# A change to a kernel

A Trainium2 kernel in raw Bass. Each change is traced through the code before it is run; then its result is given, and at the end why.

## The inputs

From the reference program:

~~~python
D_MODEL = 1024
BATCH = 1
SEQ = 256
DEPTH = 1
DEC_BATCH = 8
DEC_SEQ = 16
PAST_LEN = 128
CHUNK = 64
D_MIX = D_MODEL
D_MLSTM = D_MIX // 2
H_M = 4
DH_M = D_MLSTM // H_M
D_ATT = D_MIX - D_MLSTM
H_A = 8
DH_A = D_ATT // H_A
H_IDX = 8
D_IDX = 64
TOPK_MAX = 256
N_BUCKETS = 32
MAX_DIST = 128
N_KEYS = 128
N_EXPERTS = N_KEYS * N_KEYS
PEER_HEADS = 8
D_PKEY = 256
PEER_TOPK = 16
PEER_BLOCK = 128
EPS = 1e-6
IN_SIZES = (D_MLSTM, D_MLSTM, D_MLSTM, D_MLSTM, H_M, H_M,
            D_ATT, D_ATT, D_ATT, H_IDX * D_IDX, D_IDX, H_IDX)
D_IN = sum(IN_SIZES)
kernel_name = 'hybrid_mlstm_dsa_peer_stream_step'
_drawn_inputs = setup_inputs
def setup_inputs(seed: int = 0) -> dict:
    key = jax.random.key(seed)
    ks = jax.random.split(key, 24)
    f32 = jnp.float32
    def nrm(k, shape, s):
        return jax.random.normal(k, shape, f32) * s
    return {
        'x_prompt': nrm(ks[0], (BATCH, SEQ, D_MODEL), 1.0),
        'x_sample': nrm(ks[1], (DEC_BATCH, DEC_SEQ, D_MODEL), 1.0),
        'cache_k': nrm(ks[2], (DEPTH, DEC_BATCH, PAST_LEN, H_A, DH_A), 1.0),
        'cache_v': nrm(ks[3], (DEPTH, DEC_BATCH, PAST_LEN, H_A, DH_A), 1.0),
        'cache_kidx': nrm(ks[4], (DEPTH, DEC_BATCH, PAST_LEN, D_IDX), 1.0),
        'state_C': nrm(ks[5], (DEPTH, DEC_BATCH, H_M, DH_M, DH_M), 0.3),
        'state_n': nrm(ks[6], (DEPTH, DEC_BATCH, H_M, DH_M), 0.3),
        'state_m': nrm(ks[7], (DEPTH, DEC_BATCH, H_M), 0.5),
        'norm_mix': 1.0 + nrm(ks[8], (DEPTH, D_MODEL), 0.02),
        'w_in': nrm(ks[9], (DEPTH, D_MODEL, D_IN), D_MODEL ** -0.5),
        'b_igate': nrm(ks[10], (DEPTH, H_M), 0.1),
        'b_fgate': jnp.linspace(3.0, 6.0, H_M, dtype=f32)[None, :] + nrm(ks[11], (DEPTH, H_M), 0.1),
        'g_headnorm': 1.0 + nrm(ks[12], (DEPTH, D_MLSTM), 0.02),
        'w_out': nrm(ks[13], (DEPTH, D_MIX, D_MODEL), D_MIX ** -0.5),
        'norm_ffn': 1.0 + nrm(ks[14], (DEPTH, D_MODEL), 0.02),
        'w_peer_q': nrm(ks[15], (DEPTH, D_MODEL, PEER_HEADS * D_PKEY), D_MODEL ** -0.5),
        'peer_subkeys': nrm(ks[16], (DEPTH, PEER_HEADS, 2, N_KEYS, D_PKEY // 2), (D_PKEY // 2) ** -0.5),
        'peer_u': nrm(ks[17], (DEPTH, N_EXPERTS, D_MODEL), D_MODEL ** -0.5),
        'peer_v': nrm(ks[18], (DEPTH, N_EXPERTS, D_MODEL), 0.5),
        'rel_bias': nrm(ks[19], (N_BUCKETS, H_A), 0.5),
        'norm_final': 1.0 + nrm(ks[20], (D_MODEL,), 0.02),
    }
def setup_inputs(seed=0):
    import zlib
    import numpy as np
    out = dict(_drawn_inputs(seed))
    spreads = {}
    factors = {}
    for name, (base, spread) in spreads.items():
        noise = np.random.default_rng([zlib.crc32(name.encode()), seed]).standard_normal(out[name].shape)
        drawn = base * np.exp(spread * noise) if base else spread * noise
        out[name] = jnp.asarray(drawn.astype(out[name].dtype))
    for name, factor in factors.items():
        out[name] = (out[name] * factor).astype(out[name].dtype)
    return out
~~~

## The kernel

This version passes the check below. Parts that the changes do not touch are left out, as marked.

~~~python
from contextlib import ExitStack
import concourse.bass as bass
from concourse import mybir
F32 = mybir.dt.float32
U32 = mybir.dt.uint32
ALU = mybir.AluOpType
ACT = mybir.ActivationFunctionType
AX = mybir.AxisListType
P = 128
DM = 1024
KC = DM // P
NT = 3
T = NT * P
PROMPT = 256
HM, DH = 4, 128
HA, DA = 8, 64
JP = HA // 2
NB, LS = 8, 16
PAST = 128
LK = PAST + LS
DX = DH + 1
TOPK_P, TOPK_S = 64, 36
NSUB = 128
HC = 16
PK = 16
HK = 8 * PK
EPS = 1e-6
NEG = -1e30
TAKEN = -3e38
WS = 144
SLOTS = 8
HALF = SLOTS // 2
ROUNDS = HK // SLOTS
LATE = 2
BANKS = 6
ORDER = (2, 0, 1)
def head_steps():
    return [("G", 0), ("aq", 0), ("G", 1), ("ST", 0), ("aq", 1), ("NUM", 0), ("aq", 2), ("CN", 0), ("aq", 3),
            ("G", 2), ("ST", 1), ("ak", 0), ("NUM", 1), ("ak", 1), ("CN", 1), ("ak", 2),
            ("G", 3), ("ST", 2), ("ak", 3), ("NUM", 2), ("av", 0), ("CN", 2), ("av", 1),
            ("ST", 3), ("av", 2), ("NUM", 3), ("iq", 0), ("CN", 3), ("iq", 1), ("iq", 2), ("iq", 3)]
def psum_plan():
    plan = []
    def add(eng, *names):
        plan.extend((n, eng) for n in names)
# ... lines 46 to 54 left out
    add("A", "winter")
    add("V", "decay", "mkt0", "mkt1", "mkt2")
    for what, k in head_steps():
        add("A" if what == "ak" else "V", *([f"CN{k}{i}" for i in range(3)] if what == "CN" else [f"{what}{k}"]))
    add("A", "hmT0", "hmT1", "hmT2")
    add("V", "wht", "ri0", "ri1", "ri2", "isc")
    add("A", *[f"rp0{j}" for j in range(JP)])
    add("A", *[f"rp1{j}" for j in range(JP)])
    first, *others = ORDER
    add("V", f"ya{first}0", f"ya{first}1", "lg0", "lg1", "lg2", *[f"lp0{j}" for j in range(JP)])
    add("V", f"ya{others[0]}0", f"ya{others[0]}1")
    add("A", "pTp0", "pTp1", "pTn0", "pTn1", "pp00", "pp01")
    add("V", *[f"lp1{j}" for j in range(JP)], "oS0", "oS1", "op00", "op01", f"ya{others[1]}0", f"ya{others[1]}1")
    add("A", "pp10", "pp11", "pp12", "pp13")
    add("V", "op10", "op11")
    ys = [f"y{t}{i}" for t in ORDER for i in range(2)]
    add("V", *ys[:4])
    add("A", f"hnT{first}0", f"hnT{first}1", "qs0", "qs1")
    add("V", f"sc{first}0", f"sc{first}1", *ys[4:])
    add("A", "qs2", "qs3")
    for t in others:
        add("A", f"hnT{t}0", f"hnT{t}1")
    for what, *k in sum(query_steps(), []):
        add("A" if what == "qq" else "V", what + "".join(map(str, k)))
    return plan
def query_steps():
    a, b = ORDER[1:]
    steps = [[("qq", 0), ("qq", 1), ("sc", ORDER[0], 2), ("sc", ORDER[0], 3)] + [("qq", i) for i in range(2, 8)],
             [("qq", 8), ("qq", 9)],
             [("qq", 10), ("qq", 11), ("sc", a, 0)], [("qq", 12), ("qq", 13), ("sc", a, 1)],
             [("qq", 14), ("qq", 15)], [], [("sc", a, 2), ("sc", a, 3)], [], [], [],
             [("sc", b, 0), ("sc", b, 1)], [], [], [], [("sc", b, 2), ("sc", b, 3)]]
    return steps + [[]] * (ROUNDS - len(steps))
def routing_steps():
    steps = [("pairs", ORDER[0], 4), ("experts", 1, 4, 4)]
    for n, t in enumerate(ORDER[1:]):
        steps += [("subkeys", t, 0), ("subkeys", t, 1), ("pairs", t, 0), ("experts", 2 + 2 * n, 0, 4),
                  ("subkeys", t, 2), ("subkeys", t, 3), ("pairs", t, 4), ("experts", 3 + 2 * n, 4, 4)]
    assert len(steps) == ROUNDS + LATE
    return steps
PARTS = [(t, h0, 4) for t in ORDER for h0 in (0, 4)]
def const_columns():
    at, out = 0, {}
    for name, n in (("ident", P), ("tri", 512), ("adm", 512), ("blk", NB), ("tm", LS), ("iota", PK),
# ... lines 99 to 102 left out
def encoder_kernel(nc, d):
# ... lines 104 to 106 left out
    CC, NCONST = const_columns()
    with ExitStack() as ctx:
        arena = ctx.enter_context(nc.sbuf_tensor("arena", [P, 52992], F32))
        ps = ctx.enter_context(nc.psum_tensor("ps", [P, 8, 512], F32))
        def sem(name):
            return ctx.enter_context(nc.semaphore(name))
        def at(lo, *shape, parts=P, p0=0):
            n = 1
            for s in shape:
                n *= s
            assert lo + n <= 52992
            v = arena[p0:p0 + parts, lo:lo + n]
            names = "abcd"[:len(shape)]
            if len(shape) > 1:
                v = v.rearrange(f"p ({' '.join(names)}) -> p {' '.join(names)}",
                                **{c: s for c, s in zip(names[1:], shape[1:])})
            return v
# ... lines 124 to 128 left out
        XR, XN, MIX, RING, CONST = 0, 3072, 6144, 9216, 21504
# ... lines 130 to 133 left out
        R_R, R_LF, R_TMP, R_MT, R_MP, R_G, R_WIN, R_WK = row
        AB = 29384
# ... lines 136 to 143 left out
        KT = at(RING + 1152, JP, NB, LK)
        V = at(RING + 5760, NB, 512)
# ... lines 146 to 158 left out
        FOLD = con["fold"]
        HB = FOLD
# ... lines 161 to 191 left out
        iqT = at(AB + 2560, JP, PROMPT)
        ikT2 = at(AB + 3584, T)
        av = at(AB + 3968, NT, 512)
        qbd = at(AB + 5504, JP, NB, 2, LS)
        qibd = at(AB + 6528, JP, NB, 2, LS)
        MB = AB + 7552
        mqT = at(MB, HM, T)
# ... lines 199 to 208 left out
        CT = at(MB + 11158, HM, NB, DX)
        CP = at(MB + 15286, HM, DX)
        xs = at(MB + 6668, NT, DM)
        kbd = at(MB, JP, 2, PROMPT)
        ikbd = at(MB + 2048, 2, PROMPT)
        TB = at(MB + 2560, HA, 384)
        biasS = at(MB + 5632, LK)
        rel = at(MB + 5776, NB, LK)
        L = rel
# ... lines 218 to 220 left out
        pnf = at(MB + 7696, NB * LK)
        pTp = at(MB + 8848, NB, P)
        pTn = at(MB + 9872, NB, P)
        LP = [Lp0, at(MB + 10896, HA, PROMPT)]
        pTb = at(MB + 12944, 2, HA, P)
        subk_at = [con["tri"], hs_lo]
        assert hs_lo + 8 * NSUB <= o - 72
        subk = [at(a, 8, NSUB) for a in subk_at]
        hn = at(AB, NT, DM)
        qsT = at(AB + 3072, HC, P)
        qqT = at(AB + 5120, HC, PROMPT)
        PB = AB + 9216
        sw = at(PB, 4, NSUB)
        cand = at(PB + 512, 4, PK, PK)
        candf = at(PB + 512, 4, PK * PK)
        cand2 = at(PB + 1536, 4, PK * PK)
        oneh = at(PB + 512, 8, PK, PK)
        SM = PB + 2560
        o = SM
        svals = at(o, HC, PK)
        sidx = at(o + 256, HC, PK).bitcast(U32)
        sidxf = at(o + 512, 8, 2, PK)
        tops = at(o + 768, 8, PK)
# ... lines 244 to 252 left out
        aslot = at(o + 2560, SLOTS)
        gslot = at(o + 2568, SLOTS)
        wslot_e = at(o + 2576, SLOTS)
        isl = [at(o + 2584 + HALF * g, HALF).bitcast(U32) for g in range(2)]
        pad = at(o + 2592, 1 + SLOTS)
        diag = at(o + 2608, SLOTS, P)
        o += 2608 + SLOTS * P
        assert o <= wslot_at[3]
        assert wslot_at[4] + 4096 <= 52992
        slot_at = [MIX, FOLD] + [RING + 2 * DM * i for i in range(6)]
        slot_after = ["y11"] * 4 + ["qq3"] * 2 + ["qq7"] * 2
        slots = [at(a, 2 * DM) for a in slot_at]
        filled_s = sem("psum_filled")
        read_v = sem("psum_read_by_vector")
        read_a = sem("psum_read_by_scalar")
        x_in = [sem(f"x_in_{t}") for t in range(NT)]
        con_in = sem("constants_in")
        fold_in = sem("fold_in")
        spread_in = sem("spread_in")
# ... lines 272 to 278 left out
        wlow_in = sem("output_weights_of_mlstm_in")
        whigh_in = sem("output_weights_of_attention_in")
        gffn_in = sem("ffn_gains_in")
        subk_in = sem("subkeys_in")
        bvec_out = sem("bias_vector_out")
        tb_in = sem("bias_table_in")
# ... lines 285 to 299 left out
        qd_ok = sem("stream_queries")
# ... lines 301 to 330 left out
        def n_read(name, eng):
            return sum(e == eng for _, e in plan[:index[name] + 1])
        def filled(eng, name):
            eng.wait_ge(filled_s, index[name] + 1)
        def was_read(eng, name):
            e = plan[index[name]][1]
            eng.wait_ge(read_v if e == "V" else read_a, n_read(name, e))
        def bank(name):
            return ps[:, index[name] % BANKS, :]
# ... lines 340 to 345 left out
        def _(sp):
            def load_w(c):
                k = chunk_slot[c]
                if c == 0:
                    src = d["w_small"]
                elif c < 9:
                    src = d["w_in"][c - 1]
                else:
                    src = d["w_pq"][c - 11]
                sp.dma_start(w_small if c == 0 else wslot[k], src).then_inc(w_in[k], 16)
            for t in range(NT):
                sp.dma_start(xr[:, t, :], d["x"][P * t:P * t + P, :]).then_inc(x_in[t], 16)
# ... lines 358 to 369 left out
            sp.dma_start(kiT2[:, :, 0:PAST], d["cache_kidx"]).then_inc(kidx_in, 16)
            for j in range(JP):
                sp.dma_start(KT[:, j, :, 0:PAST], d["cache_k"][:, j]).then_inc(cache_in, 16)
            sp.wait_ge(cn_ok, HM)
# ... lines 374 to 381 left out
            sp.dma_start(TB, bass.AP(d["scratch"].tensor, 127, [[511, P], [512 * P, HA], [1, 384]])).then_inc(tb_in, 16)
            sp.dma_start(gffn, d["g_ffn"].partition_broadcast(P)).then_inc(gffn_in, 16)
            sp.dma_start(gfin, d["g_fin"].partition_broadcast(P)).then_inc(gffn_in, 16)
            filled(sp, "hmT2")
            sp.dma_start(at(FOLD, 1024), d["spreads"][:, 0:1024]).then_inc(fold_in, 16)
            sp.dma_start(at(FOLD + 1024, 1024), d["spreads"][:, 1024:2048]).then_inc(spread_in, 16)
            sp.dma_start(at(XN, 4, 512), d["w_out"][0][:, 0:4]).then_inc(wlow_in, 16)
            sp.dma_start(at(XN + 2048, 2, 512), d["w_out"][1][:, 0:2]).then_inc(wlow_in, 16)
            sp.dma_start(at(51928, 2, 512), d["w_out"][1][:, 2:4]).then_inc(wlow_in, 16)
            sp.dma_start(V, d["cache_v"]).then_inc(cache_in, 16)
            was_read(sp, "ak3")
            sp.dma_start(d["new_kidx"], ikT2[0:DA, :]).then_inc(out_s, 16)
            sp.dma_start(d["new_k"], akT).then_inc(out_s, 16)
            sp.dma_start(d["new_v"], av).then_inc(out_s, 16)
            filled(sp, "lg2")
            sp.wait_ge(out_s, 64)
            for i in range(2):
                sp.dma_start(at(RING + 2048 * i, 4, 512), d["w_out"][i][:, 4:8]).then_inc(whigh_in, 16)
            filled(sp, "oS1")
            load_w(11)
            load_w(12)
            filled(sp, "op11")
            for k in range(2):
                sp.dma_start(subk[k], d["subkeys"][:, 8 * k:8 * k + 8]).then_inc(subk_in, 16)
            load_w(13)
            load_w(14)
            for n, t in enumerate(ORDER):
                sp.wait_ge(y_ok, n + 1)
                sp.dma_start(d["y"][P * t:P * t + P, :], xr[:, t, :]).then_inc(out_s, 16)
            sp.wait_ge(out_s, 16 * (4 + NT))
        @block.gpsimd
        def _(pool):
            chain = [0]
# ... lines 415 to 447 left out
            nc.gpsimd.tensor_copy(kiT2[:, :, PAST:LK],
                                  ikT2[:, PROMPT:T].rearrange("p (b t) -> p b t", b=NB)).then_inc(kt_ok, 1)
            pool.wait_ge(cache_in, 16 * JP)
            nc.gpsimd.tensor_copy(KT[:, :, :, PAST:LK],
                                  akT[:, :, PROMPT:T].rearrange("p j (b t) -> p j b t", b=NB)).then_inc(kt_ok, 1)
            pool.wait_ge(kt_ok, 2)
            for e in range(2):
# ... lines 455 to 457 left out
                pool.wait_ge(kbd_ok, e + 1)
            def gather(n, t, i, first):
                done = n * ROUNDS + i
                for g in range(2):
# ... lines 462 to 488 left out
        def _(act):
# ... lines 490 to 501 left out
            act.activation(st[:, 4:7], st[:, 0:3], ACT.Sqrt).then_inc(sq1, 1)
            def read(name, out, func=ACT.Copy, src=None, **kw):
                filled(act, name)
                act.activation(out, src, func, **kw).then_inc(read_a, 1)
# ... lines 506 to 572 left out
            def turned(t):
                for i in range(2):
                    read(f"hnT{t}{i}", xnT[:, 4 * i:4 * i + 4, P * t:P * t + P], ACT.Copy,
                         bank(f"hnT{t}{i}").rearrange("p (c t) -> p c t", c=4))
            def stream_queries(c):
                read(f"qs{c}", qsT[:, 4 * c:4 * c + 4, :], ACT.Copy, bank(f"qs{c}").rearrange("p (g t) -> p g t", g=4))
            def gate_exp(part):
                t, h0, n = PARTS[part]
                act.wait_ge(sm_in, 4 + part)
                act.activation(gates[:, t, h0:h0 + n], gates[:, t, h0:h0 + n], ACT.Exp).then_inc(sm_ex, 1)
            act.wait_ge(ss1, 2 + HM)
            act.activation(st[:, 4:5], st[:, 0:1], ACT.Sqrt).then_inc(sq1, 1)
            turned(ORDER[0])
            stream_queries(0)
            stream_queries(1)
            act.wait_ge(ss1, 3 + HM)
            act.activation(st[:, 5:7], st[:, 1:3], ACT.Sqrt).then_inc(sq1, 1)
            stream_queries(2)
            stream_queries(3)
            gate_exp(0)
            for t in ORDER[1:]:
                turned(t)
            def gelus(n, i):
                for g in range(2):
                    act.wait_ge(a_ok, (n * ROUNDS + i) * 2 + g + 1)
                    c = slice(HALF * g, HALF * g + HALF)
                    act.activation(gslot[:, c], aslot[:, c], ACT.Gelu_apprx_tanh).then_inc(ge_ok, 1)
            steps = routing_steps()
            for n, t in enumerate(ORDER):
                if n == 0:
                    for i in range(ROUNDS):
                        for what, *k in query_steps()[i]:
                            if what == "qq":
                                read(f"qq{k[0]}", qqT[:, qq_block[k[0]], :], ACT.Copy, bank(f"qq{k[0]}")[:, 0:PROMPT])
                        gelus(n, i)
                        if steps[i][0] == "experts":
                            gate_exp(steps[i][1])
                else:
                    late = LATE if n == 1 else 0
                    for i in range(late):
                        gelus(n, i)
                        if steps[ROUNDS + i][0] == "experts":
                            gate_exp(steps[ROUNDS + i][1])
                    with act.Fori(late, ROUNDS) as i:
                        gelus(n, i)
# ... lines 618 to 620 left out
        def _(pe):
            order = [0]
            def begin(name):
                assert index[name] == order[0], (name, order[0])
                order[0] += 1
                if index[name] >= BANKS:
                    was_read(pe, plan[index[name] - BANKS][0])
                return bank(name)
            def end(mm):
                mm.then_inc(filled_s, 1)
# ... lines 631 to 752 left out
            was_read(pe, "hmT2")
            def project_out(name, t, i):
                b = begin(f"{name}{t}{i}")
                ks = range(0, 4) if name == "ya" else range(4, 8)
                for k in ks:
                    last = mm(b, mixT[:, k, P * t:P * t + P], wout[i][k], start=k == ks[0], stop=k == ks[-1])
                end(last)
            def per_stream(name, lhs, rhs_of, add_mask):
                for i in range(3):
                    b = begin(f"{name}{i}")
                    for s in range(3 * i, min(NB, 3 * i + 3)):
                        o = b[:, LK * (s - 3 * i):LK * (s - 3 * i) + LK]
                        if add_mask:
                            mm(o, spread[:, s, :], negS, start=True, stop=False, skip_group_check=True)
                        for j in range(JP):
                            last = mm(o[32 * j:32 * j + 32, :], lhs[:, j, s].rearrange("p a t -> p (a t)"), rhs_of(j, s),
                                      start=not add_mask, stop=True, skip_group_check=True)
                    end(last)
            def index_scores(q):
                nk = P * (q + 1)
                for j in range(JP):
                    b = begin(f"rp{q}{j}")
                    end(mm(b[:, 0:2 * nk], iqT[:, j, P * q:P * q + P], ikbd[:, :, 0:nk], start=True, stop=True))
            def logits(q):
                nk = P * (q + 1)
                for j in range(JP):
                    b = begin(f"lp{q}{j}")
                    end(mm(b[:, 0:2 * nk], aqT[:, j, P * q:P * q + P], kbd[:, j, :, 0:nk], start=True, stop=True))
            def turn_probs(q):
                pe.wait_ge(pP_ok, q + 1)
                for i in range(2 * (q + 1)):
                    k, hh = divmod(i, 2)
                    b = begin(f"pp{q}{i}")
                    for h in range(4):
                        last = nc.tensor.transpose(b[:, P * h:P * h + P], LP[q][:, 4 * hh + h, P * k:P * k + P], ident)
                    end(last)
            def attend(q):
                was_read(pe, f"pp{q}{2 * q + 1}")
                for i in range(2):
                    b = begin(f"op{q}{i}")
                    for jj in range(2):
                        j = 2 * i + jj
                        for k in range(q + 1):
                            last = mm(b[:, 256 * jj:256 * jj + 256], av[:, k, P * j:P * j + P],
                                      pTb[:, k, 2 * j:2 * j + 2, :], start=k == 0, stop=k == q)
                    end(last)
            per_stream("ri", qibd, lambda j, s: kiT2[:, s, :], False)
            pe.wait_ge(fold_in, 16)
            b = begin("isc")
            was_read(pe, "ri2")
            for s in range(NB):
                last = mm(b[:, 0:LK], fold[:, s, :], rel[:, s, :], start=s == 0, stop=s == NB - 1)
            end(last)
            pe.wait_ge(kbd_ok, 2)
            index_scores(0)
            index_scores(1)
            pe.wait_ge(wlow_in, 48)
            for i in range(2):
                project_out("ya", ORDER[0], i)
            pe.wait_ge(negs_ok, 1)
            pe.wait_ge(kt_ok, 2)
            pe.wait_ge(spread_in, 16)
            per_stream("lg", qbd, lambda j, s: KT[:, j, s, :], True)
            logits(0)
            for i in range(2):
                project_out("ya", ORDER[1], i)
            pe.wait_ge(pS_ok, 1)
            for i in range(2):
                b = begin(f"pTp{i}")
                for s in range(4):
                    last = nc.tensor.transpose(b[:, P * s:P * s + P], L[:, 4 * i + s, 0:PAST], ident)
                end(last)
            for i in range(2):
                b = begin(f"pTn{i}")
                for s in range(4):
                    k = 4 * i + s
                    last = nc.tensor.transpose(b[:, P * s:P * s + P], pnf[:, P * k:P * k + P], ident)
                end(last)
            turn_probs(0)
            logits(1)
            was_read(pe, "pTn1")
            pe.wait_ge(cache_in, 16 * (JP + 1))
            for i in range(2):
                b = begin(f"oS{i}")
                for jj in range(2):
                    j = 2 * i + jj
                    mm(b[:, 256 * jj:256 * jj + 256], av[:, 2, P * j:P * j + P], pTn[:, :, 32 * j:32 * j + 32],
                       start=True, stop=False, skip_group_check=True)
                    for s in range(NB):
                        last = mm(b[:, 256 * jj + 32 * s:256 * jj + 32 * s + 32], V[:, s, P * j:P * j + P],
                                  pTp[:, s, 32 * j:32 * j + 32], start=False, stop=s == NB - 1, skip_group_check=True)
                end(last)
            attend(0)
            for i in range(2):
                project_out("ya", ORDER[2], i)
            turn_probs(1)
            attend(1)
            was_read(pe, "op11")
            pe.wait_ge(whigh_in, 32)
            def turn_hn(t):
                for i in range(2):
                    b = begin(f"hnT{t}{i}")
                    for c in range(4):
                        k = 4 * i + c
                        last = nc.tensor.transpose(b[:, P * c:P * c + P], hn[:, t, P * k:P * k + P], ident)
                    end(last)
            def stream_queries(c):
                weights(11 + c)
                w = wslot[chunk_slot[11 + c]]
                b = begin(f"qs{c}")
                for g in range(4):
                    for k in range(KC):
                        last = mm(b[:, P * g:P * g + P], w[:, k, P * g:P * g + P], xnT[:, k, PROMPT:T],
                                  start=k == 0, stop=k == KC - 1)
                end(last)
            def scores(t, i):
                b = begin(f"sc{t}{i}")
                for c in range(4):
                    hc = 4 * i + c
                    q = qsT[:, hc, :] if t == ORDER[0] else qqT[:, hc, P * t:P * t + P]
                    last = mm(b[:, P * c:P * c + P], q, subk[hc // 8][:, hc % 8, :], start=True, stop=True)
                end(last)
            def prompt_query(i):
                w = wslot[chunk_slot[qq_chunk[i]]]
                weights(qq_chunk[i])
                b = begin(f"qq{i}")
                g = qq_block[i] % 4
                for k in range(KC):
                    last = mm(b[:, 0:PROMPT], w[:, k, P * g:P * g + P], xnT[:, k, 0:PROMPT], start=k == 0, stop=k == KC - 1)
                end(last)
            def weigh(n, i, first, final):
                for s in range(SLOTS):
                    pe.wait_ge(diag_ok, (n * ROUNDS + i) * SLOTS + s + 1)
                    for half in range(2):
                        last = mm(ps[:, BANKS + half, :], diag[:, s, :], slots[s][:, DM + 512 * half:DM + 512 * half + 512],
                                  start=first and s == 0, stop=final and s == SLOTS - 1, skip_group_check=True)
                    last.then_inc(used, 1)
            tt = [(t, i) for t in ORDER for i in range(2)]
            for k in tt[:4]:
                project_out("y", *k)
            pe.wait_ge(hn_ok, 1)
            turn_hn(ORDER[0])
            was_read(pe, f"hnT{ORDER[0]}1")
            stream_queries(0)
            stream_queries(1)
            pe.wait_ge(subk_in, 32)
            was_read(pe, "qs1")
            scores(ORDER[0], 0)
            scores(ORDER[0], 1)
            for k in tt[4:]:
                project_out("y", *k)
            stream_queries(2)
            stream_queries(3)
            pe.wait_ge(hn_ok, NT)
            for t in ORDER[1:]:
                turn_hn(t)
            was_read(pe, f"hnT{ORDER[-1]}1")
            for i in range(ROUNDS):
                for what, *k in query_steps()[i]:
                    if what == "qq":
                        prompt_query(*k)
                    else:
                        was_read(pe, "qs3" if k[0] == ORDER[0] else "qq7" if k[1] < 2 else f"qq{4 * k[1] + 3}")
                        scores(*k)
                weigh(0, i, i == 0, i == ROUNDS - 1)
            assert order[0] == len(plan)
            for n in range(1, NT):
                pe.wait_ge(acc_read, n)
                weigh(n, 0, True, False)
                with pe.Fori(1, ROUNDS - 1) as i:
                    weigh(n, i, False, False)
                weigh(n, ROUNDS - 1, False, True)
        @block.vector
        def _(dve):
# ... lines 927 to 932 left out
            def done(ins):
                ins.then_inc(read_v, 1)
# ... lines 935 to 937 left out
            link(last)
            v.tensor_scalar(st[:, 0:3], st[:, 0:3], 1.0 / DM, EPS, ALU.mult, ALU.add).then_inc(ss1, 1)
            dve.wait_ge(sq1, 1)
            link(v.reciprocal(st[:, 8:11], st[:, 4:7]))
            for t in range(NT):
                v.tensor_scalar(xs[:, t, :], xr[:, t, :], st[:, 8 + t:9 + t], None, ALU.mult).then_inc(xs_ok, 1)
            dve.wait_ge(con_in, 32)
            for t in range(NT):
# ... lines 946 to 1086 left out
            def keep_top(w, k, out):
                for r in range(0, k, 8):
                    link(v.max(top8, w))
                    if k - r < 8:
                        link(v.memset(top8[:, k - r:8], TAKEN))
                    link(v.match_replace(w, top8, w, TAKEN))
                link(v.tensor_scalar(out, w, TAKEN / 2, NEG, ALU.is_gt, ALU.mult))
            def index_sum(q):
                nk = P * (q + 1)
                w = workP[q]
                link(v.tensor_copy(w, adm[:, q, 0:nk]))
                for j in range(JP):
                    n = q * JP + j
                    was_read(dve, f"rp{q}{j}")
                    for e in range(2):
                        last = v.scalar_tensor_tensor(w, relbuf[:, n % 2, nk * e:nk * e + nk],
                                                      iw[:, q, 2 * j + e:2 * j + e + 1], w, ALU.mult, ALU.add)
                        if e == 0:
                            link(last)
                    last.then_inc(relu_used, 1)
                    dve.wait_ge(relu_used, n + 1)
            def prompt_logits(q):
                nk = P * (q + 1)
                for j in range(JP):
                    filled(dve, f"lp{q}{j}")
                    done(v.scalar_tensor_tensor(LP[q][:, 2 * j:2 * j + 2, :],
                                                bank(f"lp{q}{j}")[:, 0:2 * nk].rearrange("p (a l) -> p a l", a=2),
                                                DA ** -0.5, TB[:, 2 * j:2 * j + 2, P * (1 - q):P * (1 - q) + nk],
                                                ALU.mult, ALU.add))
                was_read(dve, f"lp{q}3")
                link(v.tensor_tensor(LP[q], LP[q], over(negP[q], 1, HA), ALU.add))
                v.tensor_reduce(smx[:, 1 + q, 0, :], LP[q], AX.X, ALU.max, negate=True).then_inc(sm_in, 1)
            def normed(n, rows):
                dve.wait_ge(sm_ex, n + 1)
                link(v.reciprocal(smx[:, n, 2, :], smx[:, n, 1, :]))
                return v.tensor_tensor(rows, rows, over(smx[:, n, 2, :], 2, rows.shape[2]), ALU.mult)
            def attended(name, i, lo, n):
                filled(dve, name)
                for e in range(2):
                    r = slice(64 * e, 64 * e + 64)
                    if n == LS:
                        for jj in range(2):
                            src = bank(name)[r, 256 * jj:256 * jj + 256].rearrange("p (b a t) -> p b a t", b=NB, a=2)
                            last = v.tensor_copy(
                                mixT[r, 4 + 2 * i + jj, PROMPT:T].rearrange("p (b t) -> p b t", b=NB), src[:, :, e, :])
                    else:
                        src = bank(name)[r, :].rearrange("p (j a t) -> p j a t", j=2, a=2)
                        last = v.tensor_copy(mixT[r, 4 + 2 * i:6 + 2 * i, lo:lo + P], src[:, :, e, :])
                done(last)
            def add_mix(name, t, i):
                filled(dve, f"{name}{t}{i}")
                c = slice(512 * i, 512 * i + 512)
                done(v.tensor_tensor(xr[:, t, c], xr[:, t, c], bank(f"{name}{t}{i}"), ALU.add))
            def norm_h(n, tiles):
                was_read(dve, f"y{tiles[-1]}1")
                for m, t in enumerate(tiles):
                    k = n + m
                    last = v.tensor_tensor_reduce(hn[:, t, :], xr[:, t, :], xr[:, t, :], 1.0, 0.0, ALU.mult, ALU.add,
                                                  st[:, k:k + 1])
                link(last)
                ks = slice(n, n + len(tiles))
                v.tensor_scalar(st[:, ks], st[:, ks], 1.0 / DM, EPS, ALU.mult, ALU.add).then_inc(ss1, 1)
                dve.wait_ge(sq1, 2 + HM + n)
                link(v.reciprocal(st[:, 8 + n:8 + n + len(tiles)], st[:, 4 + n:4 + n + len(tiles)]))
                for m, t in enumerate(tiles):
                    k = 8 + n + m
                    v.scalar_tensor_tensor(hn[:, t, :], xr[:, t, :], st[:, k:k + 1], gffn, ALU.mult,
                                           ALU.mult).then_inc(hn_ok, 1)
            filled(dve, "isc")
            done(v.tensor_copy(workS, bank("isc")[:, 0:LK]))
            was_read(dve, "isc")
            keep_top(workS, TOPK_S, negS)
            v.engine_nop().then_inc(negs_ok, 1)
            index_sum(0)
            index_sum(1)
            keep_top(workP[0], TOPK_P, negP[0])
            for i in range(2):
                add_mix("ya", ORDER[0], i)
            dve.wait_ge(tb_in, 16 * (1 + HA))
            for i in range(3):
                filled(dve, f"lg{i}")
                n = min(3, NB - 3 * i)
                done(v.scalar_tensor_tensor(L[:, 3 * i:3 * i + n, :],
                                            bank(f"lg{i}")[:, 0:n * LK].rearrange("p (s l) -> p s l", s=n),
                                            DA ** -0.5, over(biasS, 1, n), ALU.mult, ALU.add))
            was_read(dve, "lg2")
            v.tensor_reduce(smx[:, 0, 0, :], L, AX.X, ALU.max, negate=True).then_inc(sm_in, 1)
            prompt_logits(0)
            link(normed(0, L))
            dve.wait_ge(pn0_ok, 1)
            v.tensor_copy(pn[:, :, 0:LS], L[:, :, PAST:LK]).then_inc(pS_ok, 1)
            normed(1, LP[0]).then_inc(pP_ok, 1)
            for i in range(2):
                add_mix("ya", ORDER[1], i)
            keep_top(workP[1], TOPK_P, negP[1])
            prompt_logits(1)
            for i in range(2):
                attended(f"oS{i}", i, PROMPT, LS)
            for i in range(2):
                attended(f"op0{i}", i, 0, P)
            normed(2, LP[1]).then_inc(pP_ok, 1)
            for i in range(2):
                add_mix("ya", ORDER[2], i)
            for i in range(2):
                attended(f"op1{i}", i, P, P)
            dve.wait_ge(gffn_in, 32)
            tt = [(t, i) for t in ORDER for i in range(2)]
            for k in tt[:2]:
                add_mix("y", *k)
            norm_h(0, ORDER[:1])
            for k in tt[2:4]:
                add_mix("y", *k)
            def top16(vals, idx, srcs, scratch):
                n = len(srcs)
                for c in range(n - 1):
                    v.max(vals[c][:, 0:8], srcs[c])
                link(v.max(vals[n - 1][:, 0:8], srcs[n - 1]))
                for c in range(n):
                    v.max_index(idx[c][:, 0:8], vals[c][:, 0:8], srcs[c])
                    last = v.match_replace(scratch[c], vals[c][:, 0:8], srcs[c], TAKEN)
                link(last)
                for c in range(n - 1):
                    v.max(vals[c][:, 8:16], scratch[c])
                link(v.max(vals[n - 1][:, 8:16], scratch[n - 1]))
                for c in range(n):
                    last = v.max_index(idx[c][:, 8:16], vals[c][:, 8:16], scratch[c])
                return last
            SI, SF, SL = SM + 256, SM + 512, SM + 896
            AFF, EF = SM + 1280, SM + 1536
            sv = svals.rearrange("p (h c) k -> p h c k", c=2)
            def route_subkeys(t, i):
                filled(dve, f"sc{t}{i}")
                b = bank(f"sc{t}{i}")
                r = range(4 * i, 4 * i + 4)
                done(top16([svals[:, c, :] for c in r], [sidx[:, c, :] for c in r],
                           [b[:, P * c:P * c + P] for c in range(4)], [sw[:, c, :] for c in range(4)]))
            def route_pairs(t, h0):
                was_read(dve, f"sc{t}{h0 // 4 * 2 + 1}")
                for h in range(h0, h0 + 4):
                    last = v.tensor_tensor(cand[:, h - h0], over(sv[:, h, 0, :], 2, PK), over(sv[:, h, 1, :], 1, PK), ALU.add)
                link(last)
                r = range(h0, h0 + 4)
                link(top16([tops[:, h, :] for h in r], [sel[:, h, :] for h in r],
                           [candf[:, h - h0, :] for h in r], [cand2[:, h - h0, :] for h in r]))
            def route_experts(part):
                t, h0, n = PARTS[part]
                lo, m = PK * h0, PK * n
                sels = at(SL + lo, m).bitcast(U32)
                a, b = sela[:, lo:lo + m], selb[:, lo:lo + m]
                v.tensor_copy(at(SF + 2 * lo, 2 * m), at(SI + 2 * lo, 2 * m).bitcast(U32))
                v.tensor_single_scalar(a, sels, 4, ALU.logical_shift_right)
                link(v.tensor_single_scalar(b, sels, 15, ALU.bitwise_and))
                v.tensor_copy(at(AFF + lo, m), a)
                v.tensor_copy(at(AFF + 128 + lo, m), b)
                g = gates[:, t, h0:h0 + n]
                link(v.tensor_tensor(g, tops[:, h0:h0 + n], over(tops[:, h0:h0 + n, 0], 2, PK), ALU.subtract))
                v.engine_nop().then_inc(sm_in, 1)
                for c in range(2):
                    link(v.tensor_tensor(at(PB + 512, m, PK), over(at(AFF + 128 * c + lo, m), 2, PK),
                                         over(iota, 1, m), ALU.is_equal))
                    for h in range(n):
                        last = v.tensor_tensor(oneh[:, h], oneh[:, h], over(sidxf[:, h0 + h, c, :], 1, PK), ALU.mult)
                    link(last)
                    link(v.tensor_reduce(at(EF + 128 * c + lo, m), at(PB + 512, m, PK), AX.X, ALU.add))
                link(v.scalar_tensor_tensor(e1[:, h0:h0 + n], e1[:, h0:h0 + n], float(NSUB), e2[:, h0:h0 + n],
                                            ALU.mult, ALU.add))
                v.tensor_copy(eidx[:, t, lo:lo + m], at(EF + lo, m)).then_inc(idx_ok, 1)
                dve.wait_ge(sm_ex, 4 + part)
                link(v.tensor_reduce(st[:, 20:20 + n], g, AX.X, ALU.add))
                link(v.reciprocal(st[:, 28:28 + n], st[:, 20:20 + n]))
                link(v.tensor_tensor(g, g, over(st[:, 28:28 + n], 2, PK), ALU.mult))
            gflat = gates.rearrange("p t h k -> p t (h k)")
            def experts(n, t, i):
                for g in range(2):
                    s0 = HALF * g
                    c = slice(s0, s0 + HALF)
                    for s in range(s0, s0 + HALF):
                        dve.wait_ge(landed[s], (n * ROUNDS + i) * 16 + 16)
                        last = v.tensor_tensor_reduce(slots[s][:, 0:DM], slots[s][:, 0:DM], hn[:, t, :], 1.0, 0.0,
                                                      ALU.mult, ALU.add, aslot[:, s:s + 1])
                    last.then_inc(a_ok, 1)
                    dve.wait_ge(ge_ok, (n * ROUNDS + i) * 2 + g + 1)
                    v.tensor_tensor(wslot_e[:, c], gslot[:, c], gflat[:, t, bass.ds(i * SLOTS + s0, HALF)],
                                    ALU.mult).then_inc(w_ok, 1)
                    dve.wait_ge(w_ok, (n * ROUNDS + i) * 2 + g + 1)
                    for s in range(s0, s0 + HALF):
                        v.tensor_scalar(diag[:, s, :], ident, wslot_e[:, s:s + 1], None, ALU.mult).then_inc(diag_ok, 1)
            def finish(n, t):
                dve.wait_ge(used, HK * (n + 1))
                v.tensor_tensor(xr[:, t, 0:512], xr[:, t, 0:512], ps[:, BANKS, :], ALU.add)
                link(v.tensor_tensor(xr[:, t, 512:1024], xr[:, t, 512:1024], ps[:, BANKS + 1, :], ALU.add))
                v.engine_nop().then_inc(acc_read, 1)
                link(v.tensor_tensor_reduce(hn[:, t, :], xr[:, t, :], xr[:, t, :], 1.0, 0.0, ALU.mult, ALU.add, st[:, 59:60]))
                v.tensor_scalar(st[:, 60:61], st[:, 59:60], 1.0 / DM, EPS, ALU.mult, ALU.add).then_inc(ss1, 1)
                dve.wait_ge(sq1, 4 + HM + n)
                link(v.reciprocal(st[:, 62:63], st[:, 61:62]))
                v.scalar_tensor_tensor(xr[:, t, :], xr[:, t, :], st[:, 62:63], gfin, ALU.mult, ALU.mult).then_inc(y_ok, 1)
            def take_step(what, *k):
                if what == "subkeys":
                    route_subkeys(*k)
                elif what == "pairs":
                    route_pairs(*k)
                else:
                    assert PARTS[k[0]][1:] == tuple(k[1:])
                    route_experts(k[0])
            route_subkeys(ORDER[0], 0)
            route_subkeys(ORDER[0], 1)
            for k in tt[4:]:
                add_mix("y", *k)
            norm_h(1, ORDER[1:])
            route_pairs(ORDER[0], 0)
            route_experts(0)
            route_subkeys(ORDER[0], 2)
            route_subkeys(ORDER[0], 3)
            steps = routing_steps()
            for i in range(ROUNDS):
                experts(0, ORDER[0], i)
                take_step(*steps[i])
            finish(0, ORDER[0])
            for n in range(1, NT):
                late = LATE if n == 1 else 0
                for i in range(late):
                    experts(n, ORDER[n], i)
                    take_step(*steps[ROUNDS + i])
                with dve.Fori(late, ROUNDS) as i:
                    experts(n, ORDER[n], i)
                finish(n, ORDER[n])
def _constants():
# ... lines 1315 to 1320 left out
    tri = np.zeros((P, 512), np.float32)
    causal = np.where(p[:, None] <= p[None, :], 0.0, NEG)
    tri[:, 0:P] = causal
    tri[:, 256:384] = causal
    tri[:, 384:512] = np.where((p[:, None] // LS == p[None, :] // LS), causal, NEG)
    c[:, cc["tri"]:cc["tri"] + 512] = tri
    fold = np.zeros((HA, LS, NB, NB, LS), np.float32)
# ... lines 1328 to 1335 left out
    for q in range(2):
        limit = ((P * q + p) // 64 + 1) * 64
        c[:, cc["adm"] + PROMPT * q:cc["adm"] + PROMPT * (q + 1)] = np.where(key[None] < limit[:, None], 0.0, NEG)
    c[:, cc["blk"]:cc["blk"] + NB] = p[:, None] // LS == np.arange(NB)[None]
    c[:, cc["tm"]:cc["tm"] + LS] = p[:, None] % LS == np.arange(LS)[None]
    c[:, cc["iota"]:cc["iota"] + PK] = np.arange(PK)[None]
    rows = np.zeros((HM, 1280), np.float32)
# ... lines 1343 to 1355 left out
def kernel(x_prompt, x_sample, cache_k, cache_v, cache_kidx, state_C, state_n, state_m,
# ... lines 1357 to 1361 left out
    A = np.asarray
# ... lines 1363 to 1396 left out
    for name, a in arrays.items():
        a = np.ascontiguousarray(a)
        feed["in_" + name] = a
        d[name] = nc.dram_tensor("in_" + name, a.shape, mybir.dt.from_np(a.dtype), kind="ExternalInput").ap()
    for name, shape in outs.items():
        d[name] = nc.dram_tensor("out_" + name, shape, F32, kind="ExternalOutput").ap()
    d["scratch"] = nc.dram_tensor("scratch", (HA, P, 512), F32).ap()
# ... lines 1404 to 1419 left out
~~~

## The check

Each version is built for the chip and then run in the instruction-level simulator with its race detector on. The run must end, and the outputs must be finite and agree with the reference within bounds. A version can fail by a data race, a semaphore race, a deadlock, NaN or inf, wrong values, a read of memory that it has not written, or a refusal by the build. The simulator fills memory that was never written with NaN and refuses most reads of bytes that still belong to an earlier tile. The race detector takes semaphore waits and drains, with what follows from them, as order. Queue order serves between TensorE's matmuls and transposes, except in the row-tile case below; on another engine it does not order a compute instruction's write after an earlier compute instruction's read, whatever the distance. It also counts as data races, when nothing orders them, two engines on one PSUM bank and 32-partition quadrant, reads included; two matmuls from different row tiles of one tiling mode into one bank and quadrant; and two Pool instructions in which different Q7 cores both read or both write the same 16 partitions, the cores being counted from each operand's start partition. A wait on an engine's compute instruction covers its earlier compute instructions. Most reads of SBUF or PSUM bytes last written under another tensor's name are refused, padding included.

## Change 1, to the kernel above

~~~diff
--- before.py
+++ after.py
@@ -31,7 +31,7 @@
 SLOTS = 8
 HALF = SLOTS // 2
 ROUNDS = HK // SLOTS
-LATE = 2
+LATE = 5
 BANKS = 6
 ORDER = (2, 0, 1)
 def head_steps():
@@ -64,29 +64,27 @@
     add("V", f"ya{first}0", f"ya{first}1", "lg0", "lg1", "lg2", *[f"lp0{j}" for j in range(JP)])
     add("V", f"ya{others[0]}0", f"ya{others[0]}1")
     add("A", "pTp0", "pTp1", "pTn0", "pTn1", "pp00", "pp01")
-    add("V", *[f"lp1{j}" for j in range(JP)], "oS0", "oS1", "op00", "op01", f"ya{others[1]}0", f"ya{others[1]}1")
+    add("V", *[f"lp1{j}" for j in range(JP)], "oS0", "oS1", "op00", "op01", f"y{first}0", f"y{first}1")
     add("A", "pp10", "pp11", "pp12", "pp13")
     add("V", "op10", "op11")
-    ys = [f"y{t}{i}" for t in ORDER for i in range(2)]
-    add("V", *ys[:4])
     add("A", f"hnT{first}0", f"hnT{first}1", "qs0", "qs1")
-    add("V", f"sc{first}0", f"sc{first}1", *ys[4:])
-    add("A", "qs2", "qs3")
+    add("V", f"sc{first}0", f"sc{first}1")
+    add("V", f"ya{others[1]}0", f"ya{others[1]}1", *[f"y{t}{i}" for t in others for i in range(2)])
+    add("A", "qs2")
     for t in others:
         add("A", f"hnT{t}0", f"hnT{t}1")
     for what, *k in sum(query_steps(), []):
-        add("A" if what == "qq" else "V", what + "".join(map(str, k)))
+        add("V" if what == "sc" else "A", what + "".join(map(str, k)))
     return plan
 def query_steps():
     a, b = ORDER[1:]
-    steps = [[("qq", 0), ("qq", 1), ("sc", ORDER[0], 2), ("sc", ORDER[0], 3)] + [("qq", i) for i in range(2, 8)],
-             [("qq", 8), ("qq", 9)],
-             [("qq", 10), ("qq", 11), ("sc", a, 0)], [("qq", 12), ("qq", 13), ("sc", a, 1)],
-             [("qq", 14), ("qq", 15)], [], [("sc", a, 2), ("sc", a, 3)], [], [], [],
-             [("sc", b, 0), ("sc", b, 1)], [], [], [], [("sc", b, 2), ("sc", b, 3)]]
+    steps = [[("qq", i) for i in range(8)], [("qs", 3), ("sc", ORDER[0], 2), ("sc", ORDER[0], 3)],
+             [("qq", 8), ("qq", 9)], [("qq", 10), ("qq", 11)], [("qq", 12), ("qq", 13), ("sc", a, 0)],
+             [("qq", 14), ("qq", 15), ("sc", a, 1)], [], [("sc", a, 2), ("sc", a, 3)], [], [], [], [],
+             [("sc", b, 0), ("sc", b, 1)], [], [], [("sc", b, 2), ("sc", b, 3)]]
     return steps + [[]] * (ROUNDS - len(steps))
 def routing_steps():
-    steps = [("pairs", ORDER[0], 4), ("experts", 1, 4, 4)]
+    steps = [None, ("subkeys", ORDER[0], 2), ("subkeys", ORDER[0], 3), ("pairs", ORDER[0], 4), ("experts", 1, 4, 4)]
     for n, t in enumerate(ORDER[1:]):
         steps += [("subkeys", t, 0), ("subkeys", t, 1), ("pairs", t, 0), ("experts", 2 + 2 * n, 0, 4),
                   ("subkeys", t, 2), ("subkeys", t, 3), ("pairs", t, 4), ("experts", 3 + 2 * n, 4, 4)]
@@ -227,7 +225,7 @@
         assert hs_lo + 8 * NSUB <= o - 72
         subk = [at(a, 8, NSUB) for a in subk_at]
         hn = at(AB, NT, DM)
-        qsT = at(AB + 3072, HC, P)
+        qsT = at(FOLD, HC, P)
         qqT = at(AB + 5120, HC, PROMPT)
         PB = AB + 9216
         sw = at(PB, 4, NSUB)
@@ -259,7 +257,7 @@
         o += 2608 + SLOTS * P
         assert o <= wslot_at[3]
         assert wslot_at[4] + 4096 <= 52992
-        slot_at = [MIX, FOLD] + [RING + 2 * DM * i for i in range(6)]
+        slot_at = [MIX, AB + 3072] + [RING + 2 * DM * i for i in range(6)]
         slot_after = ["y11"] * 4 + ["qq3"] * 2 + ["qq7"] * 2
         slots = [at(a, 2 * DM) for a in slot_at]
         filled_s = sem("psum_filled")
@@ -395,14 +393,15 @@
             sp.dma_start(d["new_v"], av).then_inc(out_s, 16)
             filled(sp, "lg2")
             sp.wait_ge(out_s, 64)
+            was_read(sp, "lg2")
             for i in range(2):
                 sp.dma_start(at(RING + 2048 * i, 4, 512), d["w_out"][i][:, 4:8]).then_inc(whigh_in, 16)
+            for k in range(2):
+                sp.dma_start(subk[k], d["subkeys"][:, 8 * k:8 * k + 8]).then_inc(subk_in, 16)
             filled(sp, "oS1")
             load_w(11)
             load_w(12)
             filled(sp, "op11")
-            for k in range(2):
-                sp.dma_start(subk[k], d["subkeys"][:, 8 * k:8 * k + 8]).then_inc(subk_in, 16)
             load_w(13)
             load_w(14)
             for n, t in enumerate(ORDER):
@@ -588,10 +587,9 @@
             act.wait_ge(ss1, 3 + HM)
             act.activation(st[:, 5:7], st[:, 1:3], ACT.Sqrt).then_inc(sq1, 1)
             stream_queries(2)
-            stream_queries(3)
-            gate_exp(0)
             for t in ORDER[1:]:
                 turned(t)
+            gate_exp(0)
             def gelus(n, i):
                 for g in range(2):
                     act.wait_ge(a_ok, (n * ROUNDS + i) * 2 + g + 1)
@@ -602,10 +600,12 @@
                 if n == 0:
                     for i in range(ROUNDS):
                         for what, *k in query_steps()[i]:
-                            if what == "qq":
+                            if what == "qs":
+                                stream_queries(*k)
+                            elif what == "qq":
                                 read(f"qq{k[0]}", qqT[:, qq_block[k[0]], :], ACT.Copy, bank(f"qq{k[0]}")[:, 0:PROMPT])
                         gelus(n, i)
-                        if steps[i][0] == "experts":
+                        if steps[i] and steps[i][0] == "experts":
                             gate_exp(steps[i][1])
                 else:
                     late = LATE if n == 1 else 0
@@ -843,12 +843,12 @@
                                   pTp[:, s, 32 * j:32 * j + 32], start=False, stop=s == NB - 1, skip_group_check=True)
                 end(last)
             attend(0)
-            for i in range(2):
-                project_out("ya", ORDER[2], i)
+            was_read(pe, "oS1")
+            pe.wait_ge(whigh_in, 32)
+            for i in range(2):
+                project_out("y", ORDER[0], i)
             turn_probs(1)
             attend(1)
-            was_read(pe, "op11")
-            pe.wait_ge(whigh_in, 32)
             def turn_hn(t):
                 for i in range(2):
                     b = begin(f"hnT{t}{i}")
@@ -887,9 +887,6 @@
                         last = mm(ps[:, BANKS + half, :], diag[:, s, :], slots[s][:, DM + 512 * half:DM + 512 * half + 512],
                                   start=first and s == 0, stop=final and s == SLOTS - 1, skip_group_check=True)
                     last.then_inc(used, 1)
-            tt = [(t, i) for t in ORDER for i in range(2)]
-            for k in tt[:4]:
-                project_out("y", *k)
             pe.wait_ge(hn_ok, 1)
             turn_hn(ORDER[0])
             was_read(pe, f"hnT{ORDER[0]}1")
@@ -899,10 +896,13 @@
             was_read(pe, "qs1")
             scores(ORDER[0], 0)
             scores(ORDER[0], 1)
-            for k in tt[4:]:
-                project_out("y", *k)
+            for i in range(2):
+                project_out("ya", ORDER[2], i)
+            was_read(pe, "op11")
+            for t in ORDER[1:]:
+                for i in range(2):
+                    project_out("y", t, i)
             stream_queries(2)
-            stream_queries(3)
             pe.wait_ge(hn_ok, NT)
             for t in ORDER[1:]:
                 turn_hn(t)
@@ -911,8 +911,10 @@
                 for what, *k in query_steps()[i]:
                     if what == "qq":
                         prompt_query(*k)
+                    elif what == "qs":
+                        stream_queries(*k)
                     else:
-                        was_read(pe, "qs3" if k[0] == ORDER[0] else "qq7" if k[1] < 2 else f"qq{4 * k[1] + 3}")
+                        was_read(pe, f"qs{k[1]}" if k[0] == ORDER[0] else "qq7" if k[1] < 2 else f"qq{4 * k[1] + 3}")
                         scores(*k)
                 weigh(0, i, i == 0, i == ROUNDS - 1)
             assert order[0] == len(plan)
@@ -1185,17 +1187,12 @@
             for i in range(2):
                 attended(f"op0{i}", i, 0, P)
             normed(2, LP[1]).then_inc(pP_ok, 1)
-            for i in range(2):
-                add_mix("ya", ORDER[2], i)
+            dve.wait_ge(gffn_in, 32)
+            for i in range(2):
+                add_mix("y", ORDER[0], i)
+            norm_h(0, ORDER[:1])
             for i in range(2):
                 attended(f"op1{i}", i, P, P)
-            dve.wait_ge(gffn_in, 32)
-            tt = [(t, i) for t in ORDER for i in range(2)]
-            for k in tt[:2]:
-                add_mix("y", *k)
-            norm_h(0, ORDER[:1])
-            for k in tt[2:4]:
-                add_mix("y", *k)
             def top16(vals, idx, srcs, scratch):
                 n = len(srcs)
                 for c in range(n - 1):
@@ -1291,17 +1288,20 @@
                     route_experts(k[0])
             route_subkeys(ORDER[0], 0)
             route_subkeys(ORDER[0], 1)
-            for k in tt[4:]:
-                add_mix("y", *k)
+            for i in range(2):
+                add_mix("ya", ORDER[2], i)
+            for i in range(2):
+                add_mix("y", ORDER[1], i)
+            route_pairs(ORDER[0], 0)
+            for i in range(2):
+                add_mix("y", ORDER[2], i)
             norm_h(1, ORDER[1:])
-            route_pairs(ORDER[0], 0)
             route_experts(0)
-            route_subkeys(ORDER[0], 2)
-            route_subkeys(ORDER[0], 3)
             steps = routing_steps()
             for i in range(ROUNDS):
                 experts(0, ORDER[0], i)
-                take_step(*steps[i])
+                if steps[i]:
+                    take_step(*steps[i])
             finish(0, ORDER[0])
             for n in range(1, NT):
                 late = LATE if n == 1 else 0
~~~

### Trace

1. The hunks, in order.
- `LATE` goes from 2 to 5.
- `psum_plan`: `y20 y21` take the place of `ya10 ya11`, which move behind `sc21`, followed by `y00 y01 y10 y11`; `qs3` moves into the rounds.
- `query_steps`, `routing_steps`: re-timed; step 0 is `None`.
- `qsT` moves to `FOLD`; gather slot 1 moves to `AB + 3072`.
- SP: `was_read(sp, "lg2")` added; the `subk` loads move up behind the `whigh_in` loads; `load_w(13)`, `load_w(14)` stay behind `filled(sp, "op11")`.
- ACT: `stream_queries(3)` into round 1; `gate_exp(0)` after `turned`.
- PE: `y2i` after `attend(0)`, behind `oS1` and `whigh_in`; `ya1i` after `scores(2, 1)`; `was_read(pe, "op11")` moved in front of `y0i`, `y1i`.
- DVE: `add_mix("y", 2)` and `norm_h(0)` before `op1i`; the other `add_mix` calls, `route_pairs`, `norm_h(1)` reordered.

2. Build asserts. `routing_steps` has 5 + 16 = 21 = `ROUNDS + LATE`. `query_steps` has 16 entries. PE begins `op01, y20, y21, pp10..pp13, op10, op11, hnT20, hnT21, qs0, qs1, sc20, sc21, ya10, ya11, y00, y01, y10, y11, qs2, hnT0i, hnT1i`, which is the plan's order. The Vector reads come in the same order among themselves: `y20, y21, op10, op11, sc20, sc21, ya10, ya11, y00, y01, y10, y11`. No new operand kind appears.

3. Is there a cycle around the early `norm_h(0)`? It waits `sq1 >= 2 + HM` = 6 before DVE reads `op10`. ACT's Sqrt needs `ss1 >= 6`, which `norm_h` raises just before. With `BANKS = 6`, `pp10..pp13` need `oS0, oS1, op00, op01` read, and `pP_ok >= 2`; DVE does all of these ahead of `norm_h(0)`. `op10`, `op11` need `y20`, `y21` read, also ahead. `sc20`, `sc21` need `op10`, `op11`, read right after. The place of ACT's `pp1` reads is left out; either place is fed without `sq1`.

4. Rounds. `sc22`, `sc23` fill in round 1 and are read at steps 1, 2. `sc00` fills in round 4, read at step 5; `sc01` round 5, step 6; `sc02/03` round 7, steps 9, 10; `sc10/11` round 12, steps 13, 14; `sc12/13` round 15, steps 17, 18. Six back: `qq12` needs `sc22`, `qq13` needs `sc23`, `sc10` needs `sc00`, `sc13` needs `sc01`; each read is in an earlier round. Part 1 is routed at step 4 for round 8, part 2 at step 8 and part 3 at step 12 for the second tile, parts 4, 5 at steps 16, 20 for the third. Pool's `idx_ok` waits are left out.

5. `y2i` and the early `hn[:, 2]`. `y20` reads `mixT[:, 4:8, 256:384]`, written by `attended("oSi")`; `was_read(pe, "oS1")` orders it. `hn[:, 2]` is words `AB+2048..AB+3072`; it covers half of `iqT` (`AB+2560`), read by `index_scores`, earlier on PE than `y21`, and `norm_h` opens with `was_read(dve, "y21")`. The words below `AB+2560` are declared in lines left out; the output stores are covered anyway, since `sp.wait_ge(out_s, 64)` precedes the `whigh_in` loads that `y20` waits for. `av` starts at `AB+3968`, clear of this write while `attend(1)` still reads it.

6. `qsT` and slot 1. `FOLD..FOLD+2048` holds the fold and spread matrices, last read by `isc` and `lg`. ACT writes `qsT` after `filled(act, "qs0")`, a later TensorE instruction, so those reads are done. Slot 1 covers `AB+3072..AB+5120`: the rest of `iqT`, `ikT2`, most of `av`. Its `slot_after` is `y11`, which follows `attend(1)` and is still the last reader of `mixT` and of the output weights in `RING`.

7. The early `subk` loads. `subk[0]` is 1024 words from `con["tri"]`, so `tri` and `adm`. `adm` is read in `index_sum(0)`, `index_sum(1)`, both ahead of DVE's `lg2` read; the new `was_read(sp, "lg2")` covers them. What else lives at `hs_lo` is in lines left out, so `subk[1]` cannot be settled here.

8. What does the moved `ya1i` read, and is it still there? The low output weights are loaded to `at(XN, 4, 512)`, `at(XN + 2048, 2, 512)` and `at(51928, 2, 512)`; `ya11` with k = 2, 3 uses the last piece, words 51928..52952. In the old order `ya1i` ran before `turn_probs(1)` and `attend(1)`, so `filled(sp, "op11")` also said that these reads had finished. Now `ya1i` comes after `op11, hnT2i, qs0, qs1, sc20, sc21`.

9. Where do chunks 13 and 14 land? `wslot_at` and `chunk_slot` are left out, but printed lines bound them. `PB` = 29384 + 9216 = 38600, `SM` = 41160, `o` = 41160 + 2608 + 1024 = 44792, with `assert o <= wslot_at[3]` and `assert wslot_at[4] + 4096 <= 52992`. Chunks 11, 12 load after `oS1`, the last reader of `V` in `RING`, and gather slots 4..7 there wait for `qq3`, `qq7`. Chunks 13, 14 load after `op11`, the last reader of `pTb` at 49880..51928. Everything from `AB` to 44792 is occupied by `hn`, slot 1, `qqT` and the routing buffers. Two disjoint 4096-word slots in the 8200 words 44792..52992 put the upper one at 48888..48896, and it runs to at least 52984, over 51928..52952.

10. Order between that DMA write and `ya11`. SP waits only `filled(sp, "op11")`, then issues both loads. PE before `ya11` waits `hn_ok`, `hnT21`, `weights(11)`, `weights(12)`, `subk_in`, `qs1`, and bank reads; `weights(13)` comes at `qs2`, `weights(14)` at `qs3`, both later. `w_in[k]` of the upper slot is thus not awaited before the read, and SP never waits for `ya11` before the write. The Trainium skill, in "DMA: Bandwidth & Descriptors", states that only the full completion count tells that a DMA's data has landed, so the waits on earlier SP loads give no order either. The write and the TensorE read of words 51928..52952 are unordered on every schedule.

11. A second fault at the same place. `XN` spans 3072 words, the size of `xnT` (8 × 384), whose declaration is left out. If `xnT` is there, `turned(2)` writes `xnT[:, :, 256:384]` over the low weights, and `was_read(pe, "hnT21")` orders that write before `ya10`. This is ordered and inside the one tensor `arena`, so it gives finite wrong values in tile 1, seen only at the final comparison.

12. DVE neighbours. `add_mix("ya", 1, i)` and `add_mix("y", 1, i)` both update `xr[:, 1]`; the `link` calls of `route_pairs` between them wait on later Vector instructions and so cover the first. `norm_h(1)` waits for `y11`, then `sq1 >= 7`, whose Sqrt needs only `ss1 >= 7`. `gate_exp(0)` follows `turned(0)`, `turned(1)`, which need `hn_ok >= 3`, raised before `route_experts(0)` blocks on `sm_ex`.

13. Weighing. The build should accept the version and no cycle was found. The unordered pair of step 10 is met during the run, at `ya11` or at the load, whichever comes second; it holds on every schedule, given the slot placement of step 9. The overwritten weights of step 11 would show only afterwards as wrong values. The unsettled `subk[1]` load could only add an earlier fault, most likely of the same kind. The forecast is a data race.

Verdict before the run: it fails with a data race (chance of passing: 3 in 100).

### Result

The version failed with a data race.

~~~text
RaceCondition: Single-core race (core 0)
READ(arena) without proper synchronization with prior op WRITE(arena) that updates weights_in_4 to 16, but this READ only waited on weights_in_4 >= 0. The prior op is SDMA packets on HWDGE queue of SP (qSPDynamicHW) engines 0,1,2,3,4,5,6,7,8,9,10,11,12,13,14,15 (#48 on engine 0).
Prior Instruction I-121 :  SP DMACopy out=[dt.float32@arena_set+48896:[[52992, 128], [1, 4096]]] in=[dt.float32@in_w_pq_set+1572864:[[4096, 128], [1, 4096]]] queue=qSPDynamicHW mode=Copy oob_is_err=True cce_op=AluOpType.bypass single_packet=False ant_dge_precooked=True  update:S[weights_in_4]+=16
Current Instruction I-2060 :  PE Matmult out=[dt.float32@ps_set:[[4096, 128], [1, 512]]] in=[dt.float32@arena_set+51928:[[52992, 128], [1, 512]], dt.float32@arena_set+7040:[[52992, 128], [1, 128]]] start_tensor_calc=False stop_tensor_calc=False tile_size=(128, 128) tile_position=(0, 0) 
~~~

## Trying a fix

Steps 8 to 10 found it: `weights_in_4` is chunk 14, written at word 48896, against the `ya11` read at 51928. Moving `ya1i` back ahead of `op11` restores that order and also answers step 11; delaying `load_w(14)` alone would not.

~~~diff
--- before.py
+++ after.py
@@ -66,9 +66,10 @@
     add("A", "pTp0", "pTp1", "pTn0", "pTn1", "pp00", "pp01")
     add("V", *[f"lp1{j}" for j in range(JP)], "oS0", "oS1", "op00", "op01", f"y{first}0", f"y{first}1")
+    add("V", f"ya{others[1]}0", f"ya{others[1]}1")
     add("A", "pp10", "pp11", "pp12", "pp13")
     add("V", "op10", "op11")
     add("A", f"hnT{first}0", f"hnT{first}1", "qs0", "qs1")
     add("V", f"sc{first}0", f"sc{first}1")
-    add("V", f"ya{others[1]}0", f"ya{others[1]}1", *[f"y{t}{i}" for t in others for i in range(2)])
+    add("V", *[f"y{t}{i}" for t in others for i in range(2)])
     add("A", "qs2")
     for t in others:
@@ -848,4 +849,6 @@
             for i in range(2):
                 project_out("y", ORDER[0], i)
+            for i in range(2):
+                project_out("ya", ORDER[2], i)
             turn_probs(1)
             attend(1)
@@ -897,6 +900,4 @@
             scores(ORDER[0], 0)
             scores(ORDER[0], 1)
-            for i in range(2):
-                project_out("ya", ORDER[2], i)
             was_read(pe, "op11")
             for t in ORDER[1:]:
@@ -1193,4 +1194,6 @@
             norm_h(0, ORDER[:1])
             for i in range(2):
+                add_mix("ya", ORDER[2], i)
+            for i in range(2):
                 attended(f"op1{i}", i, P, P)
             def top16(vals, idx, srcs, scratch):
@@ -1289,6 +1292,4 @@
             route_subkeys(ORDER[0], 0)
             route_subkeys(ORDER[0], 1)
-            for i in range(2):
-                add_mix("ya", ORDER[2], i)
             for i in range(2):
                 add_mix("y", ORDER[1], i)
~~~

`filled(sp, "op11")` again follows `ya11`, and so does ACT's write of `hnT20`. With six banks, `pp12` and `pp13` wait for `y20` and `y21`, read before `norm_h(0)`; `op10` and `op11` wait for `ya10` and `ya11`, read after it, so no cycle arises. Plan, TensorE and Vector orders agree. What remains is a fault hidden so far, in the re-timed rounds or in left-out gather waits. A pass is likely. Chance of passing: 83 in 100.

The patched version passed the check.

The pass confirms that `op11` again stands behind the `ya11` read. The patch cures the fault and gives up only the late place of `ya1i`, now between `y2i` and `pp10`. That a later `load_w(14)` "alone would not" do is a guess at where `xnT` lies; a wait `filled(sp, "ya11")` before that load was not run. The patched version was not run on a chip.

## Why change 1 failed

The rule is the check's: a wait on an engine's compute instruction covers its earlier compute instructions, not its later ones. In the original kernel `project_out("ya", ORDER[2], i)` ran before `attend(1)`, so SP's wait for `op11` also covered the read of the low weights.

A chip would be harmed too (not run): by the code the load is released six PSUM groups ahead of `ya10`, so `ya11` would likely multiply by query weights.

The trace in hindsight. Steps 8 to 10 decided it; the bound 48888..48896 holds the printed 48896, though step 9 rested on left-out `wslot_at` and `chunk_slot`. In step 12, `route_pairs` does stand between the two updates of `xr[:, 1]`, but the closure rests on `link`, whose body is left out. Step 11 guessed the place of `xnT`; that was not run by itself, and the patched version runs all `ya` groups before `turned`, so it lacks that fault wherever `xnT` lies. The `subk[1]` load, left open in step 7, raised no fault in the patched version.

To carry over. When a matmul group is moved later in TensorE's order, list every `filled` or `was_read` wait on a name it now passes, since such a wait may be what released its operand bytes to a DMA or to another engine's write.
